# A change to a kernel

A Trainium2 kernel in Tile. Each change is traced through the code before it is run; then its result is given, and at the end why.

## The inputs

From the reference program:

~~~python
D_MODEL = 1024
BATCH = 1
SEQ = 1024
DEPTH = 1
DEC_BATCH = 8
DEC_SEQ = 8
PAST_LEN = 8192
PAGE_SIZE = 128
D_MIX = D_MODEL
D_A = D_MIX // 2
D_B = D_MIX - D_A
HEAD_A = 128
H_A = D_A // HEAD_A
DK = HEAD_A
DV = HEAD_A
HEAD_B = 128
H_B = D_B // HEAD_B
CHUNK_A = 64
CHUNK_B = 128
D_IN = 4 * D_A + 3 * D_B
EPS = 1e-6
kernel_name = "hymba_hgrn2_chunkmlp_step"
_first_inputs = setup_inputs
_narrow_inputs = setup_inputs
_drawn_inputs = setup_inputs
def setup_inputs(seed: int = 0) -> dict:
    key = jax.random.key(seed)
    ks = jax.random.split(key, 14)
    f32 = jnp.float32
    x_prompt = jax.random.normal(ks[0], (BATCH, SEQ, D_MODEL), f32)
    x_sample = jax.random.normal(ks[1], (DEC_BATCH, DEC_SEQ, D_MODEL), f32)
    state_hgrn = 0.3 * jax.random.normal(ks[2], (DEPTH, DEC_BATCH, H_A, DK, DV), f32)
    norm_g = 1.0 + 0.02 * jax.random.normal(ks[3], (DEPTH, D_MODEL), f32)
    w_in = jax.random.normal(ks[4], (DEPTH, D_MODEL, D_IN), f32) * D_MODEL ** -0.5
    lb_logits = 0.5 * jax.random.normal(ks[5], (DEPTH + 1, D_A), f32)
    hgrn_norm_g = 1.0 + 0.02 * jax.random.normal(ks[6], (DEPTH, D_A), f32)
    sgu_ln_g = 1.0 + 0.02 * jax.random.normal(ks[7], (DEPTH, D_B), f32)
    sgu_ln_b = 0.02 * jax.random.normal(ks[8], (DEPTH, D_B), f32)
    w_s = jax.random.normal(ks[9], (DEPTH, H_B, CHUNK_B, CHUNK_B), f32) * CHUNK_B ** -0.5
    b_s = 1.0 + 0.1 * jax.random.normal(ks[10], (DEPTH, H_B, CHUNK_B), f32)
    w_out = jax.random.normal(ks[11], (DEPTH, D_MIX, D_MODEL), f32) * D_MIX ** -0.5
    final_norm_g = 1.0 + 0.02 * jax.random.normal(ks[12], (D_MODEL,), f32)
    return {"x_prompt": x_prompt, "x_sample": x_sample, "state_hgrn": state_hgrn,
            "norm_g": norm_g, "w_in": w_in, "lb_logits": lb_logits,
            "hgrn_norm_g": hgrn_norm_g, "sgu_ln_g": sgu_ln_g, "sgu_ln_b": sgu_ln_b,
            "w_s": w_s, "b_s": b_s, "w_out": w_out, "final_norm_g": final_norm_g}
def setup_inputs(seed=0):
    import zlib
    import numpy as np
    out = dict(_first_inputs(seed))
    spreads = {}
    factors = {}
    for name, (base, spread) in spreads.items():
        noise = np.random.default_rng([zlib.crc32(name.encode()), seed]).standard_normal(out[name].shape)
        drawn = base * np.exp(spread * noise) if base else spread * noise
        out[name] = __import__('jax').numpy.asarray(drawn.astype(out[name].dtype))
    for name, factor in factors.items():
        out[name] = (out[name] * factor).astype(out[name].dtype)
    return out
def setup_inputs(seed=0):
    out = dict(_narrow_inputs(seed))
    wider = {'hgrn_norm_g': 8.4, 'sgu_ln_g': 3.18, 'sgu_ln_b': 3.33, 'final_norm_g': 3.25}
    for name, times in wider.items():
        mean = out[name].mean()
        out[name] = (mean + times * (out[name] - mean)).astype(out[name].dtype)
    return out
def setup_inputs(seed=0):
    import zlib
    import numpy as np
    out = dict(_drawn_inputs(seed))
    spreads = {}
    factors = {}
    for name, (base, spread) in spreads.items():
        noise = np.random.default_rng([zlib.crc32(name.encode()), seed]).standard_normal(out[name].shape)
        drawn = base * np.exp(spread * noise) if base else spread * noise
        out[name] = __import__('jax').numpy.asarray(drawn.astype(out[name].dtype))
    for name, factor in factors.items():
        out[name] = (out[name] * factor).astype(out[name].dtype)
    return out
~~~

## The kernel

This version passes the check below. Parts that the changes do not touch are left out, as marked.

~~~python
from collections import deque
from contextlib import ExitStack
import numpy as np
import concourse.bass as bass
import concourse.tile as tile
from concourse import mybir
from concourse._compat import with_exitstack
F32 = mybir.dt.float32
F32R = mybir.dt.float32r
AF = mybir.ActivationFunctionType
ALU = mybir.AluOpType
AX = mybir.AxisListType
PSUM = bass.MemoryType.PSUM
P = 128
D = 1024
KD = 8
SEQ = 1024
NB = 8
NS = 64
T = SEQ + NS
NH = 4
NT = 9
EPS = 1e-6
HALVES = (slice(0, 512), slice(512, 1024))
SPLIT = 4
GELU_C = 0.044715
GELU_S = 2.0 * 0.7978845608028654 * GELU_C
GROUPS = ((0, 384, 3), (384, 768, 3), (768, 1088, 2))
Q_COL, F_COL, I_COL, ZA_COL, U_COL, V_COL, ZB_COL = (512 * j for j in range(7))
def build_consts():
    parts, cols, at = [], {}, 0
    def put(name, a):
        nonlocal at
        full = np.zeros((P, a.shape[1]), np.float32)
        full[: a.shape[0]] = a
        parts.append(full)
        cols[name] = (at, at + a.shape[1])
        at += a.shape[1]
    s = np.arange(P)[:, None]
    sl = s % 32
    def versions(block, sub, t):
        n = block // sub
        out = []
        for b in range(32 // block):
            for gap in range(1, n):
                for j in range(gap, n):
                    for r in range(sub):
                        out.append((b * block + j * sub + r, b * n + j - gap))
        return out
    def level(block, sub):
        ls = versions(block, sub, None)
        return np.concatenate([(sl // sub == blk) for _, blk in ls], axis=1)
    put("ident", np.eye(P))
    diag = (sl == np.arange(32)[None, :])
    m1 = []
    for gap in (1, 2, 3):
        for b in range(8):
            for r in range(gap, 4):
                m1.append(sl == 4 * b + r - gap)
    m1 = np.concatenate([diag] + m1, axis=1)
    half = np.concatenate([(sl < 16)] * 16, axis=1)
    put("mask", np.concatenate([m1, level(16, 4), half], axis=1))
    m4 = np.concatenate([(sl // 4 == 2 * b) for b in range(4) for _ in range(4)], axis=1)
    put("mask_s", np.concatenate([m1, m4], axis=1))
    put("blk", (s // 32 == np.arange(P)[None, :] // 32))
    put("tril", (np.arange(P)[None, :] <= s))
    put("seq", (s // 8 == np.arange(8)[None, :]))
    put("seq2", (s % 64 // 8 == np.arange(8)[None, :]))
    put("four", np.broadcast_to((np.arange(P)[None, :] // 32 == np.arange(P)[None, :] % 32 // 8), (P, P)))
    put("rep", (np.arange(64)[None, :] % 8 == s)[:8])
    return np.concatenate(parts, axis=1), cols
CONSTS, CCOL = build_consts()
@with_exitstack
def trunk(ctx, tc, x_prompt, x_sample, state, norm_g, w_in, lb_logits, hgrn_g, ln_g, ln_b, w_s, b_s, w_out,
          final_g, consts, y_prompt, y_sample, st_prompt, st_sample, vc_prompt, vc_sample):
    nc = tc.nc
    V, S, G, PE = nc.vector, nc.scalar, nc.gpsimd, nc.tensor
    GATE, BLK, LOW = V, G, V
    mmul = PE.matmul
    xp = x_prompt[0]
    xs = x_sample.rearrange("b t d -> (b t) d")
    yp = y_prompt[0]
    ys = y_sample.rearrange("b t d -> (b t) d")
    win = w_in[0]
    wout = w_out[0]
    tiles = [(i * P, P) for i in range(8)] + [(SEQ, NS)]
    ctx.enter_context(tc.manual_schedule(engines={mybir.EngineType.PE}))
    keep = ctx.enter_context(tc.tile_pool(name="keep", bufs=1))
    wst = ctx.enter_context(tc.tile_pool(name="wst", bufs=2))
    hpool = tc.alloc_tile_pool(name="hpool", bufs=1, side="right")
    we = tc.alloc_tile_pool(name="we", bufs=3, side="right")
    psm = ctx.enter_context(tc.tile_pool(name="psm", bufs=3, space=PSUM))
    pss = ctx.enter_context(tc.tile_pool(name="pss", bufs=1, space=PSUM))
    psx = ctx.enter_context(tc.tile_pool(name="psx", bufs=3, space=PSUM))
    def bank(pool, name):
        return pool.tile([P, 512], F32, tag=pool.name, name=name)
    def mult(o, a, b, eng=V):
        eng.tensor_tensor(o, a, b, op=ALU.mult)
    idt = keep.tile([P, P], F32, name="idt")
    cst = keep.tile([P, CONSTS.shape[1] - P], F32, name="cst")
    def const(name):
        a, b = CCOL[name]
        return cst[:, a - P:b - P]
    half_c = keep.tile([P, 8], F32, name="half_c")
    euler = keep.tile([P, 8], F32, name="euler")
    vm = keep.tile([P, 8, 9 * P], F32, name="vm")
    vis = keep.tile([P, 512], F32, name="vis")
    hT = hpool.tile([P, 2, KD, T], F32R, name="hT")
    col12 = keep.tile([P, 12], F32, name="col12")
    lb = keep.tile([P, NH], F32, name="lb")
    lb1 = keep.tile([P, NH], F32, name="lb1")
    qs = keep.tile([P, 8, 80], F32, name="qs")
    fs = keep.tile([P, NH, NS], F32, name="fs")
    ks = keep.tile([P, NH, NS], F32, name="ks")
    zs = keep.tile([P, NH, NS], F32, name="zs")
    wtm = tc.alloc_tile_pool(name="wtm", bufs=8, reuse_waits="tile")
    px = tc.alloc_tile_pool(name="px", bufs=1, reuse_waits="tile")
    hs = wtm.tile([P, KD, 2, NS], F32R, tag="hs", bufs=1, name="hs")
    xts = {}
    def load_x(i):
        t0, n = tiles[i]
        xt = px.tile([P, D], F32, tag="xt", bufs=3, name=f"xt{i}")
        x = xp[t0:t0 + n] if i < 8 else xs
        for c in (HALVES if i == 0 else (slice(0, D),)):
            nc.sync.dma_start(xt[:n, c], x[:, c])
        xts[i] = xt
    def rsqrt_mean(out, ss, n_cols, count, rows=P):
        G.tensor_scalar(out, ss, 1.0 / count, EPS, op0=ALU.mult, op1=ALU.add)
        G.tensor_tensor(out, out, half_c[:rows, :n_cols], op=ALU.pow)
    load_x(0)
    gB = px.tile([P, D], F32, name="gB")
    nc.sync.dma_start(gB, norm_g[0].partition_broadcast(P))
    nc.sync.dma_start(idt, consts[:, 0:P])
    warm = px.tile([P, 512], F32, tag="fb", name="warm")[:, :P]
    V.memset(warm, 0.0)
# ... lines 136 to 139 left out
    def warm_up(times):
        for _ in range(times):
            mmul(wps[:, :P], lhsT=warm, rhs=warm, start=True, stop=True)
    warm_up(12)
    def square_x(i):
        n = tiles[i][1]
        xt = xts[i]
        xn = px.tile([P, D], F32, tag="xn", bufs=2, name=f"xn{i}")
        ss = px.tile([P, 2], F32, tag="ss", bufs=2, name=f"ss{i}")
        if i == 0:
            for b, c in enumerate(HALVES):
                S.activation(xn[:, c], xt[:, c], AF.Square, accum_out=ss[:, b:b + 1])
            V.tensor_scalar(ss[:, 0:1], ss[:, 0:1], D * EPS, None, op0=ALU.add)
            V.tensor_scalar(ss[:, 0:1], ss[:, 0:1], ss[:, 1:2], 1.0 / D, op0=ALU.add, op1=ALU.mult)
            G.tensor_tensor(ss[:, 0:1], ss[:, 0:1], half_c[:, 0:1], op=ALU.pow)
        else:
            S.activation(xn[:n], xt[:n], AF.Square, accum_out=ss[:n, 0:1])
            rsqrt_mean(ss[:n, 0:1], ss[:n, 0:1], 1, D, n)
        xts[i] = (xt, xn, ss)
    def scale_x(i, b):
        n = tiles[i][1]
        xt, xn, ss = xts[i]
        c = slice(512 * b, 512 * b + 512)
        V.scalar_tensor_tensor(xn[:n, c], xt[:n, c], ss[:n, 0:1], gB[:n, c], op0=ALU.mult, op1=ALU.mult)
    turned_x = {}
    def turn_x(i, b):
        n = tiles[i][1]
        xn = xts[i][1]
        ps = bank(psx, f"xps{i}_{b}")
        pv = ps.rearrange("p (k t) -> p k t", k=4)
        for k in range(4):
            PE.transpose(pv[:, k, :n], xn[:n, (4 * b + k) * P:(4 * b + k + 1) * P], idt[:n, :n])
        turned_x[i, b] = pv[:, :, :n]
    def high_x(i, b):
        t0, n = tiles[i]
        S.activation(hT[:, 0, 4 * b:4 * b + 4, t0:t0 + n], turned_x[i, b], AF.Copy)
    def low_x(i, b):
        t0, n = tiles[i]
        hi, lo = (hT[:, j, 4 * b:4 * b + 4, t0:t0 + n] for j in range(2))
        V.tensor_tensor(lo, turned_x.pop((i, b)), hi.bitcast(F32), op=ALU.subtract)
        if i == 8:
            S.activation(hs[:, 4 * b:4 * b + 4, 0], hi.bitcast(F32), AF.Copy)
            S.activation(hs[:, 4 * b:4 * b + 4, 1], lo.bitcast(F32), AF.Copy)
    def norm_x(i):
        square_x(i)
        for b in range(2):
            scale_x(i, b)
    def rows_x(i):
        for b in range(2):
            turn_x(i, b)
            high_x(i, b)
            low_x(i, b)
    wparts = {}
    def load_wtm(col, k, stage):
        st = stage[0].tile([P, 512], F32, tag=stage[1], name=f"wst{col}_{k}")
        nc.sync.dma_start(st, win[k * P:(k + 1) * P, col:col + 512])
        hi = wtm.tile([P, 512], F32R, tag="wth", name=f"wth{col}_{k}")
        lo = wtm.tile([P, 512], F32R, tag="wtl", name=f"wtl{col}_{k}")
        wparts[col, k] = (hi, lo, st)
    def high_wtm(col, k):
        hi, lo, st = wparts[col, k]
        S.activation(hi, st, AF.Copy)
    def low_wtm(col, k, eng):
        hi, lo, st = wparts[col, k]
        eng.tensor_tensor(lo, st, hi.bitcast(F32), op=ALU.subtract)
        wparts[col, k] = (hi, lo)
    def tm_part(ps, col, i, ks):
        t0, n = tiles[i]
        for k in ks:
            wh, wl = wparts[col, k]
            h, l = (hT[:, j, k, t0:t0 + n] for j in range(2))
            if i < 8:
                pairs = ((h, wh), (l, wh), (h, wl))
            else:
                pairs = ((hs[:, k].rearrange("p j t -> p (j t)"), wh), (h, wl))
            for p, (a, w) in enumerate(pairs):
                m = P if p == 0 else n
                mmul(ps[:m], lhsT=a, rhs=w, start=(k == 0 and p == 0), stop=(k == 7 and p == len(pairs) - 1),
                     skip_group_check=i == 8)
    def tm_group(col, i):
        ps = bank(psm, f"tm{col}_{i}")
        tm_part(ps, col, i, range(KD))
        return ps
    def folded(pool, ps, name, tags):
        a = pool.tile([P, 512], F32, tag=tags[0], bufs=tags[1], name=f"{name}a")
        b = pool.tile([P, 512], F32, tag=tags[2], bufs=tags[3], name=f"{name}b")
        S.activation(a, ps, AF.Copy)
        nc.sync.dma_start(b[:NS], a[NS:])
        nc.sync.dma_start(b[NS:], a[:NS])
        return a, b
    def evac_i(i, ps):
        if i < 8:
            S.activation(vm[:, 0:4, i * P:i * P + P], ps.rearrange("p (h e) -> p h e", h=NH), AF.Copy)
        else:
            a, b = folded(px, ps, "ifold", ("fa", 1, "fb", 1))
            V.tensor_tensor(vis, a, b, op=ALU.add)
    stages = [(we, "weh")] * 3 + [(we, "wel")] * 3 + [(wst, "wst")] * 2
    seq = [0, 1, 2, 3, 8, 4, 5, 6, 7]
    for k in range(KD):
        load_wtm(I_COL, k, stages[k])
        if k == 3:
            load_x(1)
    load_x(2)
    nc.sync.dma_start(cst, consts[:, P:])
    ps0 = bank(psm, "tmi0")
    with tc.manual_schedule(engines={mybir.EngineType.DVE, mybir.EngineType.Activation}):
# ... lines 246 to 278 left out
        low_x(1, 1)
        tm_part(ps0, I_COL, 0, range(5, KD))
    evac_i(0, ps0)
    norm_x(2)
    load_x(3)
    for a in range(1, NT):
# ... lines 285 to 290 left out
        if a + 1 < NT:
            rows_x(seq[a + 1])
        tm_part(ps, I_COL, seq[a], range(4, KD))
        evac_i(seq[a], ps)
    for k in range(KD):
        load_wtm(V_COL, k, stages[k])
        high_wtm(V_COL, k)
        low_wtm(V_COL, k, G if k in (3, 6) else V)
    px.release()
    pv_ = tc.alloc_tile_pool(name="pv", bufs=1, reuse_waits="tile")
    bsB = pv_.tile([P, NH, P], F32, name="bsB")
    lnB = [pv_.tile([P, 512], F32, name=f"lnB{j}") for j in range(2)]
    WT = pv_.tile([P, NH, P], F32, name="WT")
    WTs = pv_.tile([NS, NH, NB, 8], F32, name="WTs")
    rows = pv_.tile([12, P], F32, name="rows12")
    ws = pv_.tile([P, NH, P], F32, tag="va", bufs=2, name="ws")
# ... lines 307 to 312 left out
    def small_setup_1():
# ... lines 314 to 317 left out
        m = pv_.tile([P, NH], F32, name="lbm")
        e = pv_.tile([P, 2, NH], F32, name="lbe")
        V.tensor_tensor(m, l0, l1, op=ALU.max)
        V.tensor_tensor(e[:, 0], l0, m, op=ALU.subtract)
        V.tensor_tensor(e[:, 1], l1, m, op=ALU.subtract)
        ef = e.rearrange("p a b -> p (a b)")
        G.tensor_tensor(ef, euler, ef, op=ALU.pow)
# ... lines 325 to 329 left out
    def small_setup_2():
        ps = bank(psx, "psw")
        pv = ps.rearrange("p (h t) -> p h t", h=NH)
        for h in range(NH):
            PE.transpose(pv[:, h], ws[:, h], idt)
        S.activation(WT, pv, AF.Copy)
    def small_setup_3():
        ps = bank(psx, "psws")
        pv = ps[:NS, :32].rearrange("p (h t) -> p h t", h=NH)
        w8 = pv_.tile([8, NH, 8], F32, name="w8")
        V.tensor_copy(w8, WT[0:8, :, 0:8])
        mmul(ps[:NS, :32], lhsT=const("rep")[:8], rhs=w8.rearrange("p h t -> p (h t)"), start=True, stop=True)
        for h in range(NH):
            mult(WTs[:, h], pv[:, h].unsqueeze(1).to_broadcast([NS, NB, 8]),
                 const("seq")[:NS].unsqueeze(2).to_broadcast([NS, NB, 8]))
    vns = {}
    def evac_v(i, ps):
        n = tiles[i][1]
        if i == 8:
            fa, fb = folded(pv_, ps, "vfold", ("fa", 1, "fb", 1))
            src = fb[:n]
            V.tensor_tensor(src, fa[:n], fb[:n], op=ALU.add)
        else:
            src = ps[:n]
        a = pv_.tile([P, 512], F32, tag="va", bufs=2, name=f"va{i}")[:n]
        vn = pv_.tile([P, 512], F32, tag="vg", bufs=4, name=f"vg{i}")[:n]
        S.activation(a, src, AF.Square)
        V.scalar_tensor_tensor(a, a, 1.0 / GELU_C, src, op0=ALU.add, op1=ALU.mult)
        S.activation(a, a, AF.Sigmoid, scale=GELU_S)
        mult(vn, a, src)
        st = pv_.tile([P, 6], F32, tag="bst", bufs=2, name=f"bst{i}")[:n]
        mv = pv_.tile([P, 2], F32, tag="bmv", bufs=2, name=f"bmv{i}")[:n]
        rs = pv_.tile([P, 1], F32, tag="brs", bufs=2, name=f"brs{i}")[:n]
        V.bn_stats(st, vn)
        V.bn_aggr(mv, st)
        rsqrt_mean(rs, mv[:, 1:2], 1, 1.0, n)
        V.tensor_scalar(vn, vn, mv[:, 0:1], rs, op0=ALU.subtract, op1=ALU.mult)
        mult(vn, vn, lnB[0][:n])
        V.tensor_tensor(vn, vn, lnB[1][:n], op=ALU.add)
        if i == 7:
            nc.sync.dma_start(vc_prompt.rearrange("a b t h e -> (a b t) (h e)"), vn)
        if i == 8:
            nc.sync.dma_start(vc_sample.rearrange("a b t h e -> (a b t) (h e)"), vn)
        vns[i] = vn
    def mix(i):
# ... lines 375 to 378 left out
        for h in range(NH):
            rhs = WT[:, h] if i < 8 else WTs[:, h].rearrange("p b t -> p (b t)")
            mmul(pv[:, h], lhsT=vn[:, h * P:(h + 1) * P], rhs=rhs, start=True, stop=True)
        if i < 8:
            V.tensor_tensor(vm[:, 4:8, t0:t0 + n], pv, bsB, op=ALU.add)
        else:
            for h in range(NH):
                V.tensor_tensor(vm[:, 4 + h, t0:t0 + n].rearrange("p (b t) -> p b t", b=NB),
                                pv[:, h].rearrange("p (b t) -> p b t", b=NB),
                                bsB[:, h, 0:8].unsqueeze(1).to_broadcast([P, NB, 8]), op=ALU.add)
    order = []
    for h in range(NH):
        order += [(kind, h, g) for g in range(3) for kind in ("f", "q")]
        order += [(kind, h, g) for kind in ("u", "zb") for g in range(3)]
    order += [("za", h, g) for h in range(NH) for g in range(3)]
    col_of = {"f": F_COL, "q": Q_COL, "u": U_COL, "zb": ZB_COL, "za": ZA_COL}
    e_tiles = list(dict.fromkeys((kind, h) for kind, h, _ in order))
    wes = {}
    def load_we():
        if not e_tiles:
            return []
        kind, h = e_tiles.pop(0)
        col = col_of[kind] + P * h
        hi = we.tile([P, KD, P], F32R, tag="weh", name=f"weh{kind}{h}")
        lo = we.tile([P, KD, P], F32R, tag="wel", name=f"wel{kind}{h}")
        wes[kind, h] = (hi, lo)
        halves = []
        for b in range(2):
            st = wst.tile([P, 4, P], F32, tag="wst", name=f"wes{kind}{h}_{b}")
            nc.sync.dma_start(st, win[b * 512:(b + 1) * 512, col:col + P].rearrange("(k p) e -> p k e", p=P))
            halves.append((hi[:, 4 * b:4 * b + 4], lo[:, 4 * b:4 * b + 4], st))
        return halves
    def split_we(hi, lo, st, eng=G):
        S.activation(hi, st, AF.Copy)
        yield
        eng.tensor_tensor(lo, st, hi.bitcast(F32), op=ALU.subtract)
        yield
    def et_part(ps, kind, h, g, ks):
        a, b, _ = GROUPS[g]
        hi, lo = wes[kind, h]
        for k in ks:
            for p, (wt, j) in enumerate(((hi, 0), (hi, 1), (lo, 0))):
                mmul(ps[:, :b - a], lhsT=wt[:, k], rhs=hT[:, j, k, a:b], start=(k == 0 and p == 0), stop=(k == 7 and p == 2))
    def et_group(kind, h, g):
        ps = bank(psm, f"{kind}{h}_{g}")
        et_part(ps, kind, h, g, range(KD))
        return ps
# ... lines 426 to 445 left out
    pw = ctx.enter_context(tc.tile_pool(name="pw", bufs=1, reuse_waits="tile"))
    pe = ctx.enter_context(tc.tile_pool(name="pe", bufs=1, reuse_waits="tile"))
    ph = tc.alloc_tile_pool(name="ph", bufs=1, reuse_waits="tile")
    def sigmoid(ps, scale=1.0, src=None):
        n = ps.shape[1]
        sg = pe.tile([P, 384], F32, tag="sg", bufs=3, name="sg")[:, :n]
        S.activation(sg, ps if src is None else src, AF.Sigmoid, scale=scale)
        return sg
    units = {}
    born = deque()
    def evac_f(h, g, ps):
# ... lines 457 to 459 left out
        fk = ph.tile([P, 2, 384], F32, tag="fk", bufs=3, name=f"fk{h}_{g}")
# ... lines 461 to 465 left out
        S.activation(k, f, AF.Copy, bias=1.0, scale=-1.0)
# ... lines 467 to 470 left out
    def evac_q(h, g, ps):
# ... lines 472 to 474 left out
        qv = ph.tile([P, 12, 80], F32, tag="qv1", bufs=3, name=f"qv1_{h}_{g}")
# ... lines 476 to 485 left out
    def evac_u(h, g, ps):
        a, b, _ = GROUPS[g]
        ps = ps[:, :b - a]
        x2 = pe.tile([P, 384], F32, tag="sg", bufs=3, name="x2")[:, :b - a]
# ... lines 490 to 502 left out
    def evac_zb(h, g, ps):
        a, b, _ = GROUPS[g]
        ps = ps[:, :b - a]
        sg = sigmoid(ps)
        yield
        mult(sg, sg, ps)
        yield
        m = vm[:, 4 + h, a:b]
        mult(m, m, sg, GATE)
        yield
# ... lines 513 to 532 left out
    def level1(q1, f, k, k4, nblk):
        f4 = f.rearrange("p (b r) -> p b r", r=4)
        n4 = f4.shape[1]
        p2 = ph.tile([P, 192], F32, tag="p2", name="p2")[:, :2 * n4].rearrange("p (b r) -> p b r", r=2)
        a4 = ph.tile([P, 96], F32, tag="a4", name="a4")[:, :n4]
# ... lines 538 to 566 left out
    def level1_scores(d, pv, nc2):
        bc = lambda a, b, r: umask[:, a:b].rearrange("p (b r) -> p b r", r=r).unsqueeze(1).to_broadcast(
            [P, nc2, (b - a) // r, r])
        mult(d, pv[:, :, 0:32], mask[:, 0:32].unsqueeze(1).to_broadcast([P, nc2, 32]))
        yield
        d4 = d.rearrange("p c (b r) -> p c b r", r=4)
        for a, b, r in ((32, 56, 3), (56, 72, 2), (72, 80, 1)):
            V.copy_predicated(d4[:, :, :, 4 - r:4], bc(a, b, r), pv[:, :, a:b].rearrange("p c (b r) -> p c b r", r=r))
            yield
    states, plan = {}, {}
    class Unit:
        def __init__(self, h, g, qv, f, k):
            self.h, self.g, self.qv, self.f, self.k = h, g, qv, f, k
            self.t0, _, self.nch = GROUPS[g]
            self.n = 128 * self.nch
            self.c0 = self.t0 // P
            s = 3 * NH * h + 4 * g + 6
            self.window = (s - 4, s)
            self.todo, self.per = self.factors(), ((8, 4), (8, 4), (8, 4), (8, 4))
            for lag, stage in enumerate((self.scores, self.keys, self.updates, self.outputs, None, self.turn)):
                if stage:
                    plan.setdefault(s + lag, []).append(stage)
        def new(self, tag, cols, bufs=1):
            return ph.tile([P, cols], F32, tag=tag, bufs=bufs, name=f"{tag}_{self.h}_{self.g}")
        def factors(self):
# ... lines 592 to 660 left out
            seg = lambda o: q32[:, :, o:o + 32]
            ab = lambda j: a[:, :, j:j + 1].to_broadcast([P, nch, 32])
            a64 = new("a64", 6)[:, :2 * nch].rearrange("p (c j) -> p c j", j=2)
            a96 = new("a96", 3)[:, :nch]
# ... lines 665 to 693 left out
        def scores(self):
            n, nch = self.n, self.nch
            q4, q16, q32 = self.q4, self.q16, self.q32
            ps = pss.tile([P, 1024], F32, tag="pss", name=f"sc{self.h}_{self.g}")
            pv = ps[:, :256 * nch].rearrange("p (c x) -> p c x", c=nch)
            for c in range(nch):
                o = lambda j, lo, hi: pv[32 * j:32 * j + 32, c, lo:hi]
                w = lambda k, j: k[:, 128 * c + 32 * j:128 * c + 32 * j + 32]
                for j in range(4):
                    mmul(o(j, 0, 80), lhsT=w(self.k, j), rhs=self.qv[:, 4 * c + j], start=True, stop=True)
# ... lines 704 to 707 left out
                for j in range(4):
                    t = 128 * c + 32 * j
                    mmul(o(j, 128, 144), lhsT=w(self.k16, j), rhs=q16[:, t + 16:t + 32], start=True, stop=True)
                for j, (lo, hi) in enumerate(((32, 128), (128, 192), (192, 224))):
                    mmul(o(j, 144 + 32 * j, 240), lhsT=w(self.k32, j), rhs=q32[:, c, lo:hi], start=True, stop=True)
            yield
            self.st = self.new("ring", 512, 4)[:, :n].rearrange("p (c j t) -> p c j t", c=nch, j=4)
            self.pv = pv
            d = ph.tile([P, 3, 32], F32, tag="d", bufs=2, name=f"d{self.h}_{self.g}")[:, :nch]
# ... lines 717 to 726 left out
            yield
            mult(self.st, d.unsqueeze(2).to_broadcast([P, nch, 4, 32]), blk.unsqueeze(1).to_broadcast([P, nch, 4, 32]), BLK)
            yield
        def keys(self):
# ... lines 731 to 737 left out
            yield
            sf = self.st.rearrange("p c j t -> p c (j t)")
            for j in range(3):
                S.activation(sf[32 * j:32 * j + 32, :, 32 * j + 32:], self.pv[32 * j:32 * j + 32, :, 144 + 32 * j:240], AF.Copy)
                yield
        def updates(self):
            h, g, nch = self.h, self.g, self.nch
            ps = bank(psx, f"u{h}_{g}")
            for c in range(nch):
                mmul(ps[:, c * P:c * P + P], lhsT=self.kt[:, c * P:c * P + P], rhs=vm[:, h, (self.c0 + c) * P:(self.c0 + c + 1) * P],
                     start=True, stop=True)
            yield
            sn = ph.tile([P, 3, P], F32, tag="S", bufs=2, name=f"S{h}_{g}")
            prev = states.get(h)
            self.s_in = [prev]
            for c in range(nch):
                u = ps[:, c * P:c * P + P]
                if prev is None:
                    V.tensor_copy(sn[:, c], u)
                else:
                    V.scalar_tensor_tensor(sn[:, c], prev, self.a128[:, c:c + 1], u, op0=ALU.mult, op1=ALU.add)
                prev = sn[:, c]
                self.s_in.append(prev)
                yield
            states[h] = prev
            if g == 2:
                nc.sync.dma_start(st_prompt[0, 0, h], prev)
        def outputs(self):
            h, g, n, nch = self.h, self.g, self.n, self.nch
            ps = bank(psx, f"o{h}_{g}")
            for c in range(nch):
                o = ps[:, c * P:c * P + P]
                s0 = self.s_in[c]
                mmul(o, lhsT=self.st[:, c].rearrange("p j t -> p (j t)"), rhs=vm[:, h, (self.c0 + c) * P:(self.c0 + c + 1) * P],
                     start=True, stop=s0 is None)
                if s0 is not None:
                    mmul(o, lhsT=self.q128[:, c * P:c * P + P], rhs=s0, start=False, stop=True)
            yield
# ... lines 776 to 787 left out
        def turn(self):
            h, n = self.h, self.n
            ps = bank(psx, f"ot{h}_{self.g}")
            for c in range(self.nch):
                PE.transpose(ps[:, c * P:c * P + P], self.on[:, c * P:c * P + P], idt)
            yield
            S.activation(vm[:, h, self.t0:self.t0 + n], ps[:, :n], AF.Copy, scale=col12[:, 8 + h:9 + h])
            yield
    class Sample:
        def __init__(self):
            s = 3 * NH * (NH - 1) + 4 * 2 + 6 + 3
            self.window = (s - 3, s)
            self.todo, self.per = self.factors(), ((8, 4), (8, 4), (8, 4))
            plan.setdefault(s, []).append(self.scores)
            for j in range(6):
                plan.setdefault(s + 1 + j, []).append(lambda j=j: self.step(j))
        def new(self, tag, cols, bufs=1, dtype=F32):
            return ph.tile([P, cols], dtype, tag=tag, bufs=bufs, name=f"s_{tag}")
        def factors(self):
# ... lines 807 to 838 left out
            S.activation(vh, vis, AF.Copy)
            V.tensor_tensor(vh[NS:], vis[NS:], vh[NS:].bitcast(F32), op=ALU.subtract)
            yield
            self.vh = vh
            yield from self.queries(0)
            yield from self.values(0)
        def scores(self):
            both = pss.tile([P, 1024], F32, tag="pss", name="s_sc")
            pv = both[:, :192].rearrange("p (c x) -> p c x", c=2)
            self.po = both[:, 512:]
            for p in range(2):
                w = lambda k, j: k[:, 128 * p + 32 * j:128 * p + 32 * j + 32]
                for j in range(4):
                    mmul(pv[32 * j:32 * j + 32, p, 0:80], lhsT=w(self.k, j), rhs=qs[:, 4 * p + j], start=True, stop=True)
# ... lines 853 to 860 left out
            d = ph.tile([P, 3, 32], F32, tag="d", bufs=2, name="s_d")[:, :2]
# ... lines 862 to 865 left out
            yield
            self.st = self.new("k128", 384)[:, :256].rearrange("p (c j t) -> p c j t", c=2, j=4)
            mult(self.st, d.unsqueeze(2).to_broadcast([P, 2, 4, 32]), blk.unsqueeze(1).to_broadcast([P, 2, 4, 32]), BLK)
            yield
            kh = self.new("on", 512, dtype=F32R)
            kl = self.new("kt", 512, dtype=F32R)
            S.activation(kh, ps, AF.Copy)
            V.tensor_tensor(kl[:NS], ps[:NS], kh[:NS].bitcast(F32), op=ALU.subtract)
            G.memset(kl[NS:].bitcast(F32), 0.0)
            yield
            self.kh, self.kl = kh, kl
        def load(self, p):
            for hh in range(2):
                for x in range(2):
                    tag, bufs, n = ("qv1", 3, 960) if hh == 0 else ("ring", 4, 512)
                    s0 = ph.tile([P, n], F32, tag=tag, bufs=bufs, name=f"s0_{p}{hh}{x}")[:, :512].rearrange(
                        "p (b v) -> p b v", b=4)
                    nc.sync.dma_start(s0, state[0, 4 * x:4 * x + 4, 2 * p + hh].rearrange("b k v -> k b v"))
                    self.s0[2 * p + hh, x] = s0
        def queries(self, p):
            qm = ph.tile([P, 672], F32, tag="qv32", name=f"qm_{p}")[:, :512].rearrange("p (j b t) -> p j b t", j=4, b=4)
            four = const("four").rearrange("p (b t) -> p b t", b=4)
            for j in range(4):
                mult(qm[:, j], self.q8[:, 128 * p + 32 * j:128 * p + 32 * j + 32].unsqueeze(1).to_broadcast([P, 4, 32]), four, BLK)
                yield
            self.qm[p] = qm
        def values(self, h):
            for x in range(2):
                vb = ph.tile([P, 4, P], F32R, tag="fk", bufs=3, name=f"vb_{h}_{x}")
                mult(vb, self.vh[:, h * P:h * P + P].bitcast(F32).unsqueeze(1).to_broadcast([P, 4, P]),
                     const("seq2")[:, 4 * x:4 * x + 4].unsqueeze(2).to_broadcast([P, 4, P]))
                self.vb[h, x] = vb
                yield
        def step(self, j):
# ... lines 900 to 902 left out
            if j in (1, 2, 3, 4):
                after.append(self.state(j - 1))
                next(after[-1])
            if j == 5:
                after.append(self.turn())
                next(after[-1])
            yield
            if j == 4:
                after.append(self.outputs())
            for a in after:
                yield from a
# ... lines 914 to 918 left out
        def rows(self, p):
            po, qm = self.po[:, p * P:p * P + P], self.qm[p]
            for j in range(4):
                h = 2 * p + j // 2
                mmul(po[32 * j:32 * j + 32], lhsT=self.st[:, p, j], rhs=vis[:, h * P:h * P + P], start=True, stop=False)
            for b in range(4):
                for j in range(4):
                    mmul(po[32 * j:32 * j + 32], lhsT=qm[:, j, b], rhs=self.s0[2 * p + j // 2, j % 2][:, b], start=False,
                         stop=b == 3)
        def state(self, h):
            pus = []
            for x in range(2):
# ... lines 931 to 933 left out
                mmul(pu, lhsT=self.kl[:, h * P:h * P + P], rhs=vf, start=False, stop=True)
                pus.append(pu)
            yield
            for x, pu in enumerate(pus):
                four = slice(4 * x, 4 * x + 4)
                s0 = self.s0[h, x]
                for b in range(4):
                    V.scalar_tensor_tensor(s0[:, b], s0[:, b], self.a8[:, NB * h + 4 * x + b:NB * h + 4 * x + b + 1],
                                           pu[:, b * P:b * P + P], op0=ALU.mult, op1=ALU.add)
                    yield
                nc.sync.dma_start(st_sample[0, four, h].rearrange("b k v -> k b v"), s0)
        def outputs(self):
            on = self.new("k32", 256)
            ss = self.new("oss", 3, 2)[:, :2]
            for p in range(2):
                S.activation(on[:, p * P:p * P + P], self.po[:, p * P:p * P + P], AF.Square, accum_out=ss[:, p:p + 1])
            rsqrt_mean(ss, ss, 2, P)
            yield
            for p in range(2):
                S.activation(on[:, p * P:p * P + P], self.po[:, p * P:p * P + P], AF.Copy, scale=ss[:, p:p + 1])
            self.on = on
            yield
        def turn(self):
            ps = bank(psx, "s_ot")
            for p in range(2):
                PE.transpose(ps[:, p * P:p * P + P], self.on[:, p * P:p * P + P], idt)
            yield
            for h in range(NH):
                o, g = ps[:, h * NS:h * NS + NS], col12[:, 8 + h:9 + h]
                turned[h] = True
                if h in gated:
                    V.scalar_tensor_tensor(vm[:, h, SEQ:T], o, g, zs[:, h], op0=ALU.mult, op1=ALU.mult)
                else:
                    V.tensor_scalar(vm[:, h, SEQ:T], o, g, None, op0=ALU.mult)
                yield
    wo = {}
    def load_wo(pool, k, stage, lo_eng):
        hi = pool.tile([P, D], F32R, name=f"woh{k}")
        lo = pool.tile([P, D], F32R, name=f"wol{k}")
        for b in range(2):
            c = slice(512 * b, 512 * b + 512)
            st = stage[0].tile([P, 512], F32, tag=stage[1], bufs=stage[2], name=f"wos{k}_{b}")
            nc.sync.dma_start(st, wout[k * P:(k + 1) * P, c])
            S.activation(hi[:, c], st, AF.Copy)
            lo_eng.tensor_tensor(lo[:, c], st, hi[:, c].bitcast(F32), op=ALU.subtract)
        wo[k] = (hi, lo)
    def round_robin(threads):
        threads = [t for t in threads if t is not None]
        while threads:
            for t in list(threads):
                try:
                    next(t)
                except StopIteration:
                    threads.remove(t)
    FACTORS, FACTORS_S = 45, 36
    def share(unit, n):
        for _ in range(n):
            try:
                next(unit.todo)
            except StopIteration:
                unit.todo = None
                return
            yield
    def quota(m, part):
        while born and (m >= born[0].window[1] or born[0].todo is None):
            assert born[0].todo is None
            born.popleft()
        if not born or m < born[0].window[0]:
            return None
        unit = born[0]
        if part == 1 and m == unit.window[1] - 1:
            return share(unit, 999)
        return share(unit, unit.per[m - unit.window[0]][part])
    splits = deque()
    groups = list(first)
    B = {mybir.EngineType.DVE, mybir.EngineType.Activation, mybir.EngineType.Pool}
    with tc.manual_schedule(engines=B):
        for m in range(len(order) + 1):
            stages = [stage() for stage in plan.get(m, ())]
            if 3 <= m < len(order):
                kind, h, g = order[m]
                ps = bank(psm, f"{kind}{h}_{g}")
                groups.append(ps)
                et_part(ps, kind, h, g, range(SPLIT))
            for stage in stages:
                next(stage)
            if 3 <= m < len(order):
                et_part(ps, kind, h, g, range(SPLIT, KD))
            if m < len(order) and order[m][2] == 2:
                splits.extend(load_we())
            ready = []
            if m:
                kind, h, g = order[m - 1]
                ready.append(evac[kind](h, g, groups[m - 1]))
                next(ready[0])
            round_robin(ready + [quota(m, 0)])
            round_robin(stages + [quota(m, 1)] + ([split_we(*splits.popleft(), LOW)] if splits else []))
            if m == 49:
                load_wo(pw, 4, (wst, "wst", 2), V)
    while born:
        assert born.popleft().todo is None
    assert not splits and max(plan) <= len(order)
    ph.release()
    pc1 = ctx.enter_context(tc.tile_pool(name="pc1", bufs=1, reuse_waits="tile"))
    for k in (5, 6, 7):
        load_wo(pc1, k, (pc1, "wos", 6), V)
    split = {}
    def split_m(i):
        t0, n = tiles[i]
        t = pc1.tile([P, 2, 8, P], F32R, tag="mhl", bufs=2, name=f"mhl{i}")
        if i < 8:
            hi, lo = t[:, 0], t[:, 1]
        else:
            t = t.rearrange("p j k t -> p (j k t)")[:, :1024].rearrange("p (k j t) -> p k j t", j=2, t=NS)
            hi, lo = t[:, :, 0], t[:, :, 1]
        S.activation(hi, vm[:, :, t0:t0 + n], AF.Copy)
        V.tensor_tensor(lo, vm[:, :, t0:t0 + n], hi.bitcast(F32), op=ALU.subtract)
        split[i] = t
    we.release()
    hpool.release()
    pc = tc.alloc_tile_pool(name="pc", bufs=1, side="right", reuse_waits="tile")
    cseq = [0, 1, 2, 3, 8, 4, 5, 6, 7]
    xrs = {}
    def load_r(i):
        t0, n = tiles[i]
        xr = pc.tile([P, D], F32, tag="xr", bufs=2, name=f"xr{i}")
        nc.sync.dma_start(xr[:n], xp[t0:t0 + n] if i < 8 else xs)
        xrs[i] = xr
    split_m(0)
    split_m(1)
    for k in range(4):
        load_wo(pc, k, (pc1, "wos", 6), V)
    load_r(0)
    fgB = pc.tile([P, D], F32, name="fgB")
    nc.sync.dma_start(fgB, final_g.partition_broadcast(P))
    load_r(1)
    korder = [4, 5, 6, 7, 0, 1, 2, 3]
    def out_part(ps, i, c, ks):
        n = tiles[i][1]
        mt = split[i]
        for k in ks:
            wh, wl = wo[k]
            if i < 8:
                pairs = ((mt[:, 0, k], wh), (mt[:, 1, k], wh), (mt[:, 0, k], wl))
            else:
                pairs = ((mt[:, k].rearrange("p j t -> p (j t)"), wh), (mt[:, k, 0], wl))
            for p, (a, w) in enumerate(pairs):
                mm = P if p == 0 or i < 8 else n
                mmul(ps[:mm, :c.stop - c.start], lhsT=a, rhs=w[:, c], start=(k == korder[0] and p == 0),
                     stop=(k == korder[-1] and p == len(pairs) - 1), skip_group_check=i == 8)
    def finish(i, parts):
        t0, n = tiles[i]
        xr = xrs.pop(i)
        r = pc.tile([P, D], F32, tag="r", bufs=2, name=f"r{i}")
        junk = pc.tile([P, 512], F32, tag="junk", bufs=2, name=f"junk{i}")
        ss = pc.tile([P, 4], F32, tag="fss", bufs=2, name=f"fss{i}")
        for j, (ps, c) in enumerate(parts):
            w = c.stop - c.start
            V.tensor_tensor(r[:n, c], ps[:n, :w], xr[:n, c], op=ALU.add)
            if i == 8:
                fa = pc.tile([P, 512], F32, tag="junk", bufs=2, name=f"cfa{j}")
                S.activation(fa[NS:, :w], ps[NS:, :w], AF.Copy)
                nc.sync.dma_start(fa[:NS, :w], fa[NS:, :w])
                V.tensor_tensor(r[:n, c], r[:n, c], fa[:n, :w], op=ALU.add)
            S.activation(junk[:n, :w], r[:n, c], AF.Square, accum_out=ss[:n, j:j + 1])
            if j + 1 < len(parts):
                if j:
                    V.tensor_tensor(ss[:n, 0:1], ss[:n, 0:1], ss[:n, j:j + 1], op=ALU.add)
                else:
                    V.tensor_scalar(ss[:n, 0:1], ss[:n, 0:1], D * EPS, None, op0=ALU.add)
            else:
                V.tensor_scalar(ss[:n, 0:1], ss[:n, 0:1], ss[:n, j:j + 1], 1.0 / D, op0=ALU.add, op1=ALU.mult)
                G.tensor_tensor(ss[:n, 0:1], ss[:n, 0:1], half_c[:n, 0:1], op=ALU.pow)
            mult(r[:n, c], r[:n, c], fgB[:n, c])
        y = yp[t0:t0 + n] if i < 8 else ys
        for lo, hi, act in ((0, 320, False), (640, 1024, True), (320, 640, False)):
            if act:
                S.activation(r[:n, lo:hi], r[:n, lo:hi], AF.Copy, scale=ss[:n, 0:1])
            else:
                V.tensor_scalar(r[:n, lo:hi], r[:n, lo:hi], ss[:n, 0:1], None, op0=ALU.mult)
            if i == cseq[-1]:
                nc.sync.dma_start(y[:, lo:hi], r[:n, lo:hi])
        if i != cseq[-1]:
            nc.sync.dma_start(y, r[:n])
    parts = {}
    early = [(0, 0), (0, 1), (1, 0)]
    for i, b in early:
        parts[i, b] = bank(psm, f"out{i}_{b}")
        out_part(parts[i, b], i, HALVES[b], korder[:4])
    for i, b in early:
        out_part(parts[i, b], i, HALVES[b], korder[4:])
    for a, i in enumerate(cseq):
        cols = HALVES if a < NT - 1 else (slice(0, 512), slice(512, 768), slice(768, 1024))
        got = []
        for b, c in enumerate(cols):
            if (i, b) not in parts:
                parts[i, b] = bank(psm, f"out{i}_{b}")
                out_part(parts[i, b], i, c, korder)
            got.append((parts.pop((i, b)), c))
        if a + 2 < NT:
            load_r(cseq[a + 2])
            split_m(cseq[a + 2])
        finish(i, got)
    pc.release()
_INS = ["x_prompt", "x_sample", "state_hgrn", "norm_g", "w_in", "lb_logits", "hgrn_norm_g", "sgu_ln_g", "sgu_ln_b",
        "w_s", "b_s", "w_out", "final_norm_g"]
_OUTS = [(1, SEQ, D), (NB, 8, D), (1, 1, NH, P, P), (1, NB, NH, P, P), (1, 1, P, NH, P), (1, NB, 8, NH, P)]
def kernel(**inputs):
    import concourse.bacc as bacc
    from concourse.bass_utils import run_bass_kernel_spmd
    nc = bacc.Bacc("TRN2", target_bir_lowering=False, num_devices=1)
    arrays, args = {}, []
    for name in _INS:
        a = np.ascontiguousarray(inputs[name])
        arrays[f"in_{name}"] = a
        args.append(nc.dram_tensor(f"in_{name}", a.shape, mybir.dt.from_np(a.dtype), kind="ExternalInput").ap())
    arrays["in_consts"] = CONSTS
    args.append(nc.dram_tensor("in_consts", CONSTS.shape, F32, kind="ExternalInput").ap())
    for i, shape in enumerate(_OUTS):
        args.append(nc.dram_tensor(f"out_{i}", shape, F32, kind="ExternalOutput").ap())
    with tile.TileContext(nc) as tc:
        trunk(tc, *args)
    r = run_bass_kernel_spmd(nc, [arrays], core_ids=[0])
    return tuple(r.results[0][f"out_{i}"] for i in range(len(_OUTS)))
~~~

## The check

Each version is built for the chip and then run in the instruction-level simulator with its race detector on. The run must end, and the outputs must be finite and agree with the reference within bounds. A version can fail by a data race, a semaphore race, a deadlock, NaN or inf, wrong values, a read of memory that it has not written, or a refusal by the build. The simulator fills memory that was never written with NaN and refuses most reads of bytes that still belong to an earlier tile. Tile gives a tile its slot at its first write; tiles of one tag take their slots in the order in which the code first writes them, while other ready work may be reordered; a deadlock over slots is found when the kernel is built.

## Change 1, to the kernel above

~~~diff
--- before.py
+++ after.py
@@ -87,8 +87,8 @@
     ctx.enter_context(tc.manual_schedule(engines={mybir.EngineType.PE}))
     keep = ctx.enter_context(tc.tile_pool(name="keep", bufs=1))
     wst = ctx.enter_context(tc.tile_pool(name="wst", bufs=2))
+    we = ctx.enter_context(tc.tile_pool(name="we", bufs=3, side="right"))
     hpool = tc.alloc_tile_pool(name="hpool", bufs=1, side="right")
-    we = tc.alloc_tile_pool(name="we", bufs=3, side="right")
     psm = ctx.enter_context(tc.tile_pool(name="psm", bufs=3, space=PSUM))
     pss = ctx.enter_context(tc.tile_pool(name="pss", bufs=1, space=PSUM))
     psx = ctx.enter_context(tc.tile_pool(name="psx", bufs=3, space=PSUM))
@@ -966,17 +966,6 @@
                 else:
                     V.tensor_scalar(vm[:, h, SEQ:T], o, g, None, op0=ALU.mult)
                 yield
-    wo = {}
-    def load_wo(pool, k, stage, lo_eng):
-        hi = pool.tile([P, D], F32R, name=f"woh{k}")
-        lo = pool.tile([P, D], F32R, name=f"wol{k}")
-        for b in range(2):
-            c = slice(512 * b, 512 * b + 512)
-            st = stage[0].tile([P, 512], F32, tag=stage[1], bufs=stage[2], name=f"wos{k}_{b}")
-            nc.sync.dma_start(st, wout[k * P:(k + 1) * P, c])
-            S.activation(hi[:, c], st, AF.Copy)
-            lo_eng.tensor_tensor(lo[:, c], st, hi[:, c].bitcast(F32), op=ALU.subtract)
-        wo[k] = (hi, lo)
     def round_robin(threads):
         threads = [t for t in threads if t is not None]
         while threads:
@@ -1004,6 +993,33 @@
         if part == 1 and m == unit.window[1] - 1:
             return share(unit, 999)
         return share(unit, unit.per[m - unit.window[0]][part])
+    wo = {}
+    def load_wo(k, pool=None, stage=None):
+        if k == 4:
+            hi, lo = (pw.tile([P, D], F32R, name=f"wo{j}{k}") for j in range(2))
+        elif k < 4 or k == 7:
+            hi, lo = (pool.tile([P, D], F32R, name=f"wo{j}{k}") for j in range(2))
+        else:
+            hi, lo = (we.tile([P, KD, P], F32R, tag=t, name=f"{t}_o{k}").rearrange("p k e -> p (k e)") for t in ("weh", "wel"))
+        wo[k] = (hi, lo)
+        halves = []
+        for b in range(2):
+            c = slice(512 * b, 512 * b + 512)
+            st = stage() if stage else wst.tile([P, 512], F32, tag="wst", name=f"wos{k}_{b}")
+            nc.sync.dma_start(st, wout[k * P:(k + 1) * P, c])
+            halves.append((hi[:, c], lo[:, c], st))
+        return halves
+    firsts = []
+    def split_first():
+        firsts.extend(we.tile([P, KD, P], F32R, tag=t, name=f"mf{t}").rearrange("p k e -> p (k e)").rearrange(
+            "p (k t) -> p k t", k=4) for t in ("weh", "wel"))
+        hi, lo = firsts
+        for t in range(2):
+            c = slice(t * P, t * P + P)
+            S.activation(hi[:, :, c], vm[:, 4:8, c], AF.Copy)
+            yield
+            V.tensor_tensor(lo[:, :, c], vm[:, 4:8, c], hi[:, :, c].bitcast(F32), op=ALU.subtract)
+            yield
     splits = deque()
     groups = list(first)
     B = {mybir.EngineType.DVE, mybir.EngineType.Activation, mybir.EngineType.Pool}
@@ -1020,24 +1036,40 @@
             if 3 <= m < len(order):
                 et_part(ps, kind, h, g, range(SPLIT, KD))
             if m < len(order) and order[m][2] == 2:
-                splits.extend(load_we())
+                splits.extend((m + 1, a) for a in load_we())
+            if m in (48, 53, 59):
+                splits.extend((m + 1, a) for a in load_wo(4 + (48, 53, 59).index(m)))
             ready = []
             if m:
                 kind, h, g = order[m - 1]
                 ready.append(evac[kind](h, g, groups[m - 1]))
                 next(ready[0])
             round_robin(ready + [quota(m, 0)])
-            round_robin(stages + [quota(m, 1)] + ([split_we(*splits.popleft(), LOW)] if splits else []))
-            if m == 49:
-                load_wo(pw, 4, (wst, "wst", 2), V)
+            late = []
+            if splits and splits[0][0] <= m:
+                late.append(split_we(*splits.popleft()[1], LOW))
+            if m == 57:
+                late.append(split_first())
+            round_robin(stages + [quota(m, 1)] + late)
     while born:
         assert born.popleft().todo is None
-    assert not splits and max(plan) <= len(order)
+    while splits:
+        list(split_we(*splits.popleft()[1], LOW))
+    assert max(plan) <= len(order)
     ph.release()
     pc1 = ctx.enter_context(tc.tile_pool(name="pc1", bufs=1, reuse_waits="tile"))
-    for k in (5, 6, 7):
-        load_wo(pc1, k, (pc1, "wos", 6), V)
     split = {}
+    def split_wo(k, pool, stage=None):
+        for a in load_wo(k, pool, stage):
+            list(split_we(*a, V))
+    def split_01():
+        t = pc1.tile([P, 2, 8, P], F32R, tag="mhl", bufs=2, name="mhl01").rearrange("p j k t -> p j (k t)").rearrange(
+            "p j (k t) -> p j k t", k=4)
+        S.activation(t[:, 0], vm[:, 0:4, 0:2 * P], AF.Copy)
+        V.tensor_tensor(t[:, 1], vm[:, 0:4, 0:2 * P], t[:, 0].bitcast(F32), op=ALU.subtract)
+        for i in range(2):
+            c = slice(i * P, i * P + P)
+            split[i] = lambda j, k, c=c: t[:, j, k, c] if k < 4 else firsts[j][:, k - 4, c]
     def split_m(i):
         t0, n = tiles[i]
         t = pc1.tile([P, 2, 8, P], F32R, tag="mhl", bufs=2, name=f"mhl{i}")
@@ -1048,9 +1080,12 @@
             hi, lo = t[:, :, 0], t[:, :, 1]
         S.activation(hi, vm[:, :, t0:t0 + n], AF.Copy)
         V.tensor_tensor(lo, vm[:, :, t0:t0 + n], hi.bitcast(F32), op=ALU.subtract)
-        split[i] = t
-    we.release()
+        if i < 8:
+            split[i] = lambda j, k: t[:, j, k]
+        else:
+            split[i] = lambda j, k: t[:, k].rearrange("p j t -> p (j t)") if j is None else t[:, k, j]
     hpool.release()
+    split_wo(7, pc1)
     pc = tc.alloc_tile_pool(name="pc", bufs=1, side="right", reuse_waits="tile")
     cseq = [0, 1, 2, 3, 8, 4, 5, 6, 7]
     xrs = {}
@@ -1059,10 +1094,9 @@
         xr = pc.tile([P, D], F32, tag="xr", bufs=2, name=f"xr{i}")
         nc.sync.dma_start(xr[:n], xp[t0:t0 + n] if i < 8 else xs)
         xrs[i] = xr
-    split_m(0)
-    split_m(1)
+    split_01()
     for k in range(4):
-        load_wo(pc, k, (pc1, "wos", 6), V)
+        split_wo(k, pc, lambda: pc1.tile([P, 512], F32, tag="wos", bufs=6, name="wos"))
     load_r(0)
     fgB = pc.tile([P, D], F32, name="fgB")
     nc.sync.dma_start(fgB, final_g.partition_broadcast(P))
@@ -1074,9 +1108,9 @@
         for k in ks:
             wh, wl = wo[k]
             if i < 8:
-                pairs = ((mt[:, 0, k], wh), (mt[:, 1, k], wh), (mt[:, 0, k], wl))
+                pairs = ((mt(0, k), wh), (mt(1, k), wh), (mt(0, k), wl))
             else:
-                pairs = ((mt[:, k].rearrange("p j t -> p (j t)"), wh), (mt[:, k, 0], wl))
+                pairs = ((mt(None, k), wh), (mt(0, k), wl))
             for p, (a, w) in enumerate(pairs):
                 mm = P if p == 0 or i < 8 else n
                 mmul(ps[:mm, :c.stop - c.start], lhsT=a, rhs=w[:, c], start=(k == korder[0] and p == 0),
@@ -1119,7 +1153,9 @@
     early = [(0, 0), (0, 1), (1, 0)]
     for i, b in early:
         parts[i, b] = bank(psm, f"out{i}_{b}")
-        out_part(parts[i, b], i, HALVES[b], korder[:4])
+        out_part(parts[i, b], i, HALVES[b], korder[:3])
+    for i, b in early:
+        out_part(parts[i, b], i, HALVES[b], korder[3:4])
     for i, b in early:
         out_part(parts[i, b], i, HALVES[b], korder[4:])
     for a, i in enumerate(cseq):
~~~

### Trace

1. Hunks, in order.
- `we` moves below `hpool` on the right side and becomes a context pool. It has tags `weh`/`wel`, three slots each of 4096 bytes.
- The old `load_wo` is removed. The new one returns `(hi, lo, st)` halves: k=4 in `pw`, k=5 and 6 in `we`, k=7 and 0..3 in a pool that is passed in.
- `split_first` puts `vm[:, 4:8, 0:256]` into one `weh` and one `wel` tile.
- In the loop, splits carry an earliest m. Weight loads come at m = 48, 53 and 59, and `split_first` at m = 57.
- After the loop the leftover splits are drained, and `pc1` keeps only wo7, `wos` and `mhl`.
- `split_01` puts heads 0..3 of 256 tokens in one `mhl` tile. `split[i]` becomes a function.
- `we.release()` goes, and wo7 is split after `hpool.release()`.
- `out_part` calls `mt(j, k)`. The early groups run korder as 3 + 1 + 4.

2. Pool stack. The right side now holds `we`, then `hpool`. `hpool.release()` pops the top, `pc` goes in its place, `pc.release()` pops that, and the context closes `we` last. The left pools close independently. The release order is last in, first out.

3. Space after `hpool` is gone. `we` is 3·2·4096 = 24576 bytes. `pc` has wo0..3 at 32768, `xr` 8192, `fgB` 4096, `r` 8192, `junk` 4096 and a small `fss`, about 57.4 KB. The old `hT` was 2·8·1088·4 = 69632 bytes, so `pc` fits inside its range. `pc1` falls from 24+12+16 = 52 KiB to 8+12+16 = 36 KiB. During the main loop the same pools are live as before. Space closes.

4. Which `we` slots are free when? `order` has 48 + 12 = 60 entries. Third groups fall at 12h+4, 12h+5, 12h+8, 12h+11, then at 50, 53, 56, 59. There are 20 weight tiles. The lines with the first loads are left out; the loop starts at m=3, whose tiles are f0 and q0 with u0 next, and three slots fit three initial loads. Tile 4 (zb0) then loads at m=4 and tile 20 (za3) at m=50. Each load follows the last `et_part` of the tile three places earlier: za3 follows za0, which ends at m=50.
 - wo5 is tile 21 and takes the slot of za1, whose groups are 51..53. The load call at m=53 stands after `et_part(..., range(SPLIT, KD))`.
 - The `mf` tiles are number 22 and take the slot of za2, last read at m=56. Their first write is at m=57.
 - wo6 is number 23 and takes the slot of za3, last read at m=59. Its first write is at m=60.
 No tile waits for a reader that stands later on PE.

5. Do the delayed splits still arrive before PE reads them? One is popped per m, when `splits[0][0] <= m`.
 - First trips: m=4 pushes two (5), m=5 pushes two (6). Pops at 5, 6 serve zb0, read at m=9; pops at 7, 8 serve f1, read at m=12. m=8 pushes q1, popped at 9 and 10, read at 13.
 - Middle: m=16 pushes zb1, popped at 17, 18, read at 21; m=17 pushes f2, popped at 19, 20, read at 24.
 - End: m=47 pushes za2, popped at 48, 49, read at 54. m=48 pushes wo4, popped at 50, 51. m=50 pushes za3, popped at 52, 53, read at 57. m=53 pushes wo5, popped at 54, 55. m=59 pushes wo6, one half popped at 60 and the other by `while splits:`.
 All writes precede their PE reads in program order, so the dependency is recorded as producer then reader.

6. Can the two `wst` slots lock up? At m=5 two more staging DMAs are written while the two from m=4 are unread. Each waits for the split of the tile two places earlier, which stands earlier on ACT and DVE: the third staging tile needs the m=5 pop, and its own split is at m=7. At m=48 the same holds: wo4's stages wait for pops at 48 and 49, and its splits are at 50 and 51. The waiting instructions are DMAs on SP, which is not under `manual_schedule`. wo7 asks for its stages after both wo6 splits have been written. No cycle forms.

7. Is `vm[:, 4:8, 0:256]` final at m=57? The writers are `mix`, `evac_u` (partly left out) and `evac_zb` with `mult(m, m, sg, GATE)`. The last zb group is order[47], evacuated at m=48. The `za` groups belong to the attention heads, although `evac_za` is left out; the printed sample gating writes `vm[:, h, SEQ:T]` with h<4. Heads 0..3 are read only in `split_01`, after the loop. The copies hold final values.

8. Shapes. An `mf` tile is [128, 8, 128] → [128, 1024] → [128, 4, 256]; `hi[:, :, c]` is [128, 4, 128] and so is `vm[:, 4:8, c]`. `t` in `split_01` becomes [128, 2, 4, 256], matching `vm[:, 0:4, 0:2 * P]`. `firsts[j][:, k - 4, c]` is [128, 128] for k = 4..7, and `t[:, j, k, c]` for k = 0..3. Both are F32R in SBUF with unit step. Does the lambda pick a wrong token range? `c=c` binds each i's slice. In `split_m`, `t` is local to each call. For i=8, `mt(None, k)` is the old joined pair and `mt(0, k)` is `t[:, k, 0]`, as before.

9. Names. `pool.tile([P, D], F32R, name=f"wo{j}{k}")` has no tag. If the tag were the target variable, the earlier `hi` for four k in a one-slot pool would have shared a slot while all were live, so an explicit name distinguishes them, as it does for `lnB{j}`. wo00..wo13 are distinct in `pc`; wo07 and wo17 are in `pc1`. The stage lambda repeats the name `wos` under its tag, as `sigmoid` repeats `sg`.

10. `mhl` has two slots. `mhl01` takes one and tile 2 the other at a=0. Tile 3 needs `mhl01` back at a=1, after `out_part(parts[1,1], ...)` has been written. The `mf` tiles have no successor. The wait is met by matmuls already in the PE order.

11. Accumulation. The three early banks each start at k=4, p=0 and stop at k=3, p=2; splitting korder[:4] into 3 and 1 keeps 4,5,6,7,0,1,2,3 in every bank. The Trainium skill's PSUM page says that a starting matmul clears only its own 2 KiB bank × quadrants; each early group is a `bank(psm, ...)` of 512 fp32, so none clears another's bits. For tile 1's second half, `out_part(..., korder)` runs all eight.

12. Engines of the added work: ACT reads SBUF and writes SBUF, and DVE subtracts two SBUF operands, both over all 128 partitions. The VectorE page's hang needs two SBUF inputs in different quadrants; all of these start at partition 0.

13. Weighing. No fault was found. The riskiest new access is the write of the `mf` tiles into the slot of za2 at m=57. It is closed by the last `et_part` of za2 at m=56 and by `if m == 57:`. The remaining doubt is the count of initial `load_we` calls in lines left out. The forecast is that the version passes.

Verdict before the run: it passes the check (chance of passing: 87 in 100).

### Result

The version passed the check.

## Why change 1 passed

A near version deadlocked:

~~~text
DeadlockException: Deadlock detected!
Tile s0_101_5074 (needed by I-5075, InstDMACopy from kernel.py::883) is waiting for a slot of tag 'qv1' of pool 'ph' (bufs=3); all of that tag's slots are held by s0_000_4735, s0_001_4737, s0_100_5072.
Tile mfweh_5012 (needed by I-5014, InstActivation from kernel.py::1019) is waiting for a slot of tag 'weh' of pool 'we' (bufs=3); all of that tag's slots are held by weh_o5_4726, wehza2_4506, wehza3_4720.
Tile wos6_1_5124 (needed by I-5125, InstDMACopy from kernel.py::1009) is waiting for a slot of tag 'wst' of pool 'wst' (bufs=2); all of that tag's slots are held by wos5_1_4730, wos6_0_5122.
[cut]
~~~

From that version to this one:

~~~diff
--- before.py
+++ after.py
@@ -1038,6 +1038,6 @@
             if m < len(order) and order[m][2] == 2:
                 splits.extend((m + 1, a) for a in load_we())
-            if m in (48, 50, 56):
-                splits.extend((m + 1, a) for a in load_wo(4 + (48, 50, 56).index(m)))
+            if m in (48, 53, 59):
+                splits.extend((m + 1, a) for a in load_wo(4 + (48, 53, 59).index(m)))
             ready = []
             if m:
@@ -1049,10 +1049,12 @@
             if splits and splits[0][0] <= m:
                 late.append(split_we(*splits.popleft()[1], LOW))
-            if m == 54:
+            if m == 57:
                 late.append(split_first())
             round_robin(stages + [quota(m, 1)] + late)
     while born:
         assert born.popleft().todo is None
-    assert not splits and max(plan) <= len(order)
+    while splits:
+        list(split_we(*splits.popleft()[1], LOW))
+    assert max(plan) <= len(order)
     ph.release()
     pc1 = ctx.enter_context(tc.tile_pool(name="pc1", bufs=1, reuse_waits="tile"))
~~~

The tightest place is the reuse of the three `weh`/`wel` slots while ACT, DVE and PE run in written order. `load_we` asks for za3 at m=50, and its split first writes it at m=52. `mfweh`, from `split_first`, is the second tile to ask after za3, behind wo5, so it needs za2's slot. PE reads za2 at m=54, 55 and 56. `if m == 57:` writes the `S.activation(hi[:, :, c], ...)` after those matmuls.

The near version called it at m=54. Its message says that `mfweh_5012` waits while `weh_o5_4726`, `wehza2_4506` and `wehza3_4720` hold the tag. The blocked activation stands on ACT ahead of the later evacuations and Sample steps. Likely PE stalls in those stages' matmuls, which precede za2's last `et_part`, so za2 is never released. The waits of `s0_101` (for a slot that `state(0)` frees) and `wos6_1` (for wo5's second split) are then likely consequences.

Moving wo6 matters too. Loaded at m=56, it would be split at m=57 ahead of `split_first` in `late` and take za2's slot, leaving `mfweh` to wait for za3, read until m=59 (not run). At m=59 it is first written at m=60. The rule on slots comes from the check's statement and the message.

On a chip. No chip run of this version is shown, and a pass in the simulator leaves that open.

The trace in hindsight. Step 4 decided it: it counts 20 weight tiles and gives wo5, `mf` and wo6 the slots of za1, za2 and za3, free after m=53, 56 and 59. Step 13 names the same access.

One phrase in step 4 is false: "the loop starts at m=3". The code has `for m in range(len(order) + 1)`; only its `et_part` calls begin at m=3. The slot count does not depend on it.

Step 4 rested on left-out lines for the three initial loads; the message's holders wo5, za2 and za3 fit that count. Step 7 rested partly on the left-out `evac_za` and `evac_u`; the simulator's pass supports it. Its sentence that heads 0..3 "are read only in `split_01`" is true only of the new copies: `updates` and `outputs` also read `vm[:, h, ...]` inside the loop. The verdict does not depend on it, because `split_first` copies only heads 4..7.

To carry over. When new tiles join a rotating tag whose writers run in manual order, list the tag's first writes in code order and check that the last reader of the tile that many slots earlier is written before each of them, or at least does not depend on work that stands behind that write on its engine.
